# A change to a kernel

A Trainium2 kernel in Tile. Each change is traced through the code before it is run; then its result is given, and at the end why.

## The inputs

From the reference program:

~~~python
D_MODEL = 1024
BATCH = 1
SEQ = 512
DEPTH = 2
GRID_W = 64
CTX_LEN = 256
N_MIXERS = 4
HEAD_DIM = 64
ATTN_SCALE = HEAD_DIM ** -0.5
ROPE_THETA = 10000.0
NORM_EPS = 1e-6
Q_BLOCK = 128
N_MOD = 6
DA_HEADS = D_MODEL // (2 * HEAD_DIM)
NA_HEADS = D_MODEL // HEAD_DIM
NA_ROWS_MAX = 8
NA_COLS = 16
LRU_WIDTH = D_MODEL
LRU_BLOCK = 256
LRU_BLOCKS = LRU_WIDTH // LRU_BLOCK
LRU_CONV = 4
LRU_C = 8.0
GQA_Q_HEADS = D_MODEL // HEAD_DIM
GQA_KV_HEADS = GQA_Q_HEADS // 4
D_FF = 4 * D_MODEL
kernel_name = 'hybrid_interleaved_diffusion_block'
~~~

The reference program's inputs, by name, type and shape:

~~~text
x: float32 [1, 512, 1024]
c: float32 [1, 1024]
ctx: float32 [1, 256, 1024]
c_ctx: float32 [1024]
norm1_g: float32 [2, 1024]
norm2_g: float32 [2, 1024]
w_mod: float32 [2, 1024, 6144]
b_mod: float32 [2, 6144]
w_mlp1: float32 [2, 1024, 4096]
w_mlp2: float32 [2, 4096, 1024]
a_w_qkv: float32 [1, 1024, 3072]
a_q_norm_g: float32 [1, 64]
a_k_norm_g: float32 [1, 64]
a_lambda_q1: float32 [1, 64]
a_lambda_k1: float32 [1, 64]
a_lambda_q2: float32 [1, 64]
a_lambda_k2: float32 [1, 64]
a_subln_g: float32 [1, 128]
a_w_o: float32 [1, 1024, 1024]
b_w_qkv: float32 [1, 1024, 3072]
b_q_norm_g: float32 [1, 64]
b_k_norm_g: float32 [1, 64]
b_rpb: float32 [1, 16, 15, 31]
b_w_o: float32 [1, 1024, 1024]
c_w_in: float32 [0, 1024, 2048]
c_conv_w: float32 [0, 4, 1024]
c_conv_b: float32 [0, 1024]
c_fwd_w_a: float32 [0, 4, 256, 256]
c_fwd_b_a: float32 [0, 1024]
c_fwd_w_x: float32 [0, 4, 256, 256]
c_fwd_b_x: float32 [0, 1024]
c_fwd_lam: float32 [0, 1024]
c_bwd_w_a: float32 [0, 4, 256, 256]
c_bwd_b_a: float32 [0, 1024]
c_bwd_w_x: float32 [0, 4, 256, 256]
c_bwd_b_x: float32 [0, 1024]
c_bwd_lam: float32 [0, 1024]
c_w_o: float32 [0, 1024, 1024]
d_w_qkv: float32 [0, 1024, 1536]
d_q_norm_g: float32 [0, 64]
d_k_norm_g: float32 [0, 64]
d_w_o: float32 [0, 1024, 1024]
~~~

## The kernel

This version passes the check below. Parts that the changes do not touch are left out, as marked.

~~~python
import math
from contextlib import ExitStack, contextmanager
import numpy as np
import concourse.bass as bass
import concourse.tile as tile
from concourse import mybir
from concourse.masks import make_identity
F32 = mybir.dt.float32
F32R = mybir.dt.float32r
AF = mybir.ActivationFunctionType
ALU = mybir.AluOpType
AX = mybir.AxisListType.X
PSUM = bass.MemoryType.PSUM
DRAM = bass.MemoryType.DRAM
P = 128
D = 1024
KT = 8
NCTX = 256
NLAT = 512
T = NCTX + NLAT
NT = T // P
HEADS0 = 8
GROUPS1 = 8
NFF = 32
EPS = 1e-6
LAM_INIT = 0.8 - 0.6 * math.exp(-0.3 * 0)
NEG = -1e30
# ... lines 28 to 38 stand in the diff
PS_ATTN1 = dict(B=2, S=3, A=3)
PS_MLP1 = dict(D0=1, A=2, B=2, D1=1)
PASSES = ((0, 0), (0, 1), (1, 0))
class Block:
    def __init__(self, tc, ctx, a):
        self.tc = tc
        self.nc = tc.nc
        self.a = a
        self.n = 0
        pool = lambda name, bufs, **kw: ctx.enter_context(tc.tile_pool(name=name, bufs=bufs, **kw))
        self.const = pool("const", 1)
        self.wpool = pool("wpool", 5)
# ... lines 51 to 57 stand in the diff
    def pst(self, tag, shape=(P, 512)):
        self.n += 1
        return self.psum[tag].tile(list(shape), F32, tag=tag, name=f"P{tag}{self.n}", bufs=self.pbufs[tag])
    @contextmanager
    def psum_phase(self, name, **banks):
        with ExitStack() as st:
            self.psum, self.pbufs = {}, {}
            for tag, n in banks.items():
                self.psum[tag] = st.enter_context(
                    self.tc.tile_pool(name=name + tag, bufs=n, space=PSUM, reuse_waits="tile"))
                self.pbufs[tag] = n
            yield
# ... lines 70 to 72 left out
    def wload(self, src, n, tile=None, eng=None):
        nc = self.nc
        raw = self.rpool.tile([P, 1024], F32, tag="R", name=self._name("R"))[:, :n]
        nc.sync.dma_start(raw, src)
        w = tile
        if w is None:
            w = self.wpool.tile([P, 2, 1024], F32R, tag="W", name=self._name("W"))
        nc.scalar.activation(w[:, 0, :n], raw, AF.Copy)
        (eng or nc.gpsimd).tensor_sub(w[:, 1, :n], raw, w[:, 0, :n].bitcast(F32))
        return w
    def mod_load(self, l, n, early=False):
        src = self.a["wmod"][l, n]
        if early:
            w = self.wpool.tile([P, 2048], F32, tag="W", name=self._name("W"))
            self.nc.sync.dma_start(w, src)
            ws = [w]
        else:
            ws = [self.rpool.tile([P, 1024], F32, tag="R", name=self._name("R")) for s in range(2)]
            for s in range(2):
                self.nc.sync.dma_start(ws[s], src[:, 1024 * s:1024 * s + 1024])
        return l, n, [w[:, o:o + 256] for w in ws for o in range(0, w.shape[1], 256)]
    def setup(self):
        nc, a, c = self.nc, self.a, self.const
        self.ident = c.tile([P, P], F32, name="ident")
        make_identity(nc, self.ident)
        cv = c.tile([P, KT, 2], F32, name="cv")
        nc.sync.dma_start(cv, a["cv"])
        self.sel = c.tile([P, 32], F32, name="sel")
        nc.scalar.dma_start(self.sel, a["sel"])
        self.bT = c.tile([P, 2, 6, KT], F32, name="bT")
        nc.scalar.dma_start(self.bT, a["bmodT"])
        self.gT = c.tile([P, 2, 2, KT], F32, name="gT")
# ... lines 105 to 110 stand in the diff
        nc.scalar.activation(e, cv, AF.Exp, scale=-1.0)
        nc.vector.tensor_scalar_add(e, e, 1.0)
        r = self.sbt('SA', [P, KT, 2])
        nc.vector.reciprocal(r, e)
        nc.vector.tensor_mul(self.silu[:, :, 0:2], cv, r)
        self.mA = c.tile([P, 2, 2, KT, 2], F32, name="mA")
        self.mB = c.tile([P, 2, 2, KT, 2], F32, name="mB")
        self.gates = self.dram.tile([2, 2, 2, D], F32, name="gates")
    def load_layer0(self):
        nc, a, c = self.nc, self.a, self.const
        g = self.sbt('Y', [P, 4, 64])
        nc.scalar.dma_start(g, a["again"].rearrange("(o r) d -> o r d", o=1).to_broadcast([P, 4, 64]))
        cs = self.sbt('N', [P, 2, 4, 64])
        nc.scalar.dma_start(cs, a["rope"])
        lv = self.sbt('Y', [P, 4, 64])
        nc.scalar.dma_start(lv, a["alam"].rearrange("(o r) d -> o r d", o=1).to_broadcast([P, 4, 64]))
# ... lines 127 to 129 left out
    def setup_layer0(self, g, cs, lv):
        nc, c = self.nc, self.const
        nc.vector.tensor_scalar_mul(g[:, 0:2, :], g[:, 0:2, :], 0.125)
        self.rope = self.sbt('C4', [P, 4, 2, 2, 64])
        for s in range(2):
            for qk in range(2):
                nc.vector.tensor_mul(
                    self.rope[:, :, s, qk, :], cs[:, s, :, :],
                    g[:, 2 * qk + s:2 * qk + s + 1, :].to_broadcast([P, 4, 64]))
        self.cgain = c.tile([P, 2, 64], F32, name="cgain")
        nc.vector.tensor_copy(self.cgain, g[:, 0:4:2, :])
        pr = self.sbt('Y', [P, 2, 64])
        nc.vector.tensor_mul(pr, lv[:, 0:4:2, :], lv[:, 1:4:2, :])
        s2 = self.sbt('SA', [P, 2])
        nc.vector.tensor_reduce(s2, pr, op=ALU.add, axis=AX)
        e2 = self.sbt('SA', [P, 2])
        nc.scalar.activation(e2, s2, AF.Exp)
# ... lines 147 to 150 left out
        self.oT0 = self.dram.tile([HEADS0, P, T], F32, name="oT0")
    def setup_layer1(self):
        nc, a, c = self.nc, self.a, self.const
        bg = self.sbt('SA', [P, 2])
        nc.scalar.dma_start(bg, a["bgain"])
        self.gqk = c.tile([P, 1], F32, name="gqk")
        nc.vector.tensor_scalar(self.gqk, bg[:, 0:1], bg[:, 1:2], 0.125, op0=ALU.mult, op1=ALU.mult)
        self.mask = self.sbt('C4', [P, 3, 256])
        nc.scalar.dma_start(self.mask, a["mask"])
        self.oT1 = self.dram.tile([GROUPS1, P, NLAT], F32, name="oT1")
        self.x2 = self.dram.tile([4, P, D], F32, name="x2")
    def mod_chunk(self, l, n, raws):
        nc = self.nc
        sec, qtr = n // 4, n % 4
        ps = self.pst('A')
        for kt in range(KT):
            q = kt % 4
            nc.tensor.matmul(ps[32 * q:32 * q + 32, 0:256], self.silu[:, kt, :], raws[kt],
                             start=kt < 4, stop=kt >= 4)
        sb = self.sbt('T', [P, 256])
        nc.scalar.activation(sb, ps[:, 0:256], AF.Copy)
        if sec in (2, 5):
            nc.tensor.matmul(ps[0:32, 256:512], self.sel, sb, start=True, stop=True)
            br = self.sbt('T', [2, 256])
            nc.scalar.dma_start(
                br, self.a["bmod"][l, sec:sec + 1, 256 * qtr:256 * qtr + 256].to_broadcast([2, 256]))
# ... lines 177 to 183 left out
        ks = slice(2 * qtr, 2 * qtr + 2)
        bias = self.bT[:, l, sec, ks, None].to_broadcast([P, 2, 2])
        src = ps[:, 256:260].rearrange("p (k s) -> p k s", s=2)
        if sec % 3 == 0:
            nc.vector.tensor_add(self.mB[:, l, norm, ks, :], src, bias)
        else:
            t = self.sbt('SQ', [P, 2, 2])
            nc.vector.tensor_add(t, src, bias)
            nc.vector.scalar_tensor_tensor(
# ... lines 193 to 200 stand in the diff
    def normed(self, halves):
        nc = self.nc
        xn = self.sbt('N', [P, D])
        ss = self.sbt('SA', [P, 2])
        for i, h in enumerate(halves):
            nc.scalar.activation(xn[:, 512 * i:512 * i + 512], h, AF.Square, scale=1.0 / 32.0,
                                 accum_out=ss[:, i:i + 1])
        s1 = self.sbt('SA', [P, 1])
        nc.vector.tensor_add(s1, ss[:, 0:1], ss[:, 1:2])
        r = self.rstd(s1, 1, 'SA')
        for i, h in enumerate(halves):
            nc.vector.tensor_scalar_mul(xn[:, 512 * i:512 * i + 512], h, r[:, 0:1])
        return xn
    def modulated(self, xns, tiles, l, norm, hT, tag):
        nc = self.nc
        s = 1 if tiles[0] < 2 else 0
        n = P * len(tiles)
        cols = slice(P * tiles[0], P * tiles[0] + n)
        per = {'S': 6, 'D': 4, 'S1': 2, 'B1': 2}[tag]
        bank = None
        for kt in range(KT):
            if kt % per == 0:
                bank = self.pst(tag[0], (P, 256 * per))
                for k in range(kt, min(kt + per, KT)):
                    for j, xn in enumerate(xns):
                        o = 256 * (k - kt) + P * j
                        nc.tensor.transpose(bank[:, o:o + P], xn[:, P * k:P * k + P], self.ident)
            ps = bank[:, 256 * (kt % per):]
            f = self.sbt('Y', [P, n])
            nc.scalar.activation(f, ps[:, :n], AF.Identity, bias=self.mB[:, l, norm, kt, s:s + 1],
                                 scale=self.mA[:, l, norm, kt, s:s + 1])
            nc.vector.tensor_copy(hT[kt][:, 0, cols], f)
            nc.vector.tensor_sub(hT[kt][:, 1, cols], f, hT[kt][:, 0, cols].bitcast(F32))
    def normed_early(self, xs):
        nc = self.nc
        tiles = []
        for i in range(NT):
            x = self.sbt('Q', [P, D])
            nc.sync.dma_start(x, xs[i])
            tiles.append(x)
        xnT = [self.sbt('EX'[j % 2], [P, 2, T]) for j in range(4)]
        for i, x in enumerate(tiles):
            junk = self.sbt('N', [P, D])
            ss = self.sbt('SA', [P, 1])
            nc.scalar.activation(junk, x, AF.Square, scale=1.0 / 32.0, accum_out=ss[:, 0:1])
            r = self.rstd(ss, 1, 'SA')
            nc.vector.tensor_scalar_mul(x, x, r[:, 0:1])
            for hf in range(2):
                ps = self.pst('A')
                for j in range(4):
                    nc.tensor.transpose(ps[:, P * j:P * j + P], x[:, P * (4 * hf + j):P * (4 * hf + j) + P], self.ident)
                for u in range(2):
                    dst = xnT[2 * hf + u][:, :, P * i:P * i + P]
                    src = ps[:, 256 * u:256 * u + 256].rearrange("p (k c) -> p k c", k=2)
                    if u == 0:
                        nc.scalar.activation(dst, src, AF.Copy)
                    else:
                        nc.vector.tensor_copy(dst, src)
        return xnT
    def first_head(self, xnT, mods):
        nc = self.nc
        hT, accs = [], {}
        for i in range(NT):
            accs[i] = self.pst(f"Q{i}")
        w = {}
        def modulate_pair(kp):
            for _ in range(2):
                mods.load(True)
            w[kp] = self.wload(self.a["wqa"][0, kp], 768)
            for _ in range(2):
                mods.chunk()
            for kt in (2 * kp, 2 * kp + 1):
                h = self.sbt('H', [P, 2, T], F32R)
                f = xnT[kt // 2][:, kt % 2, :]
                for s, cols in ((0, slice(NCTX, T)), (1, slice(0, NCTX))):
                    nc.vector.tensor_scalar(f[:, cols], f[:, cols], self.mA[:, 0, 0, kt, s:s + 1],
                                            self.mB[:, 0, 0, kt, s:s + 1], op0=ALU.mult, op1=ALU.add)
                    nc.scalar.activation(h[:, 0, cols], f[:, cols], AF.Copy)
                    eng = nc.vector if kt % 2 == 0 else nc.gpsimd
                    eng.tensor_sub(h[:, 1, cols], f[:, cols], h[:, 0, cols].bitcast(F32))
                hT.append(h)
        modulate_pair(0)
        for kp in range(4):
            if kp + 1 < 4:
                modulate_pair(kp + 1)
            for i in range(NT):
                for kt in (2 * kp, 2 * kp + 1):
                    for p, (x, y) in enumerate(PASSES):
                        o = 384 * (kt % 2)
# ... lines 290 to 317 stand in the diff
        lo, hi = slice(0, 64), slice(64, 128)
        for m, (a, b) in enumerate(((lo, hi), (hi, lo))):
            if gain is None:
                nc.scalar.activation(q[a, m, cols], ps[a], AF.Copy)
                nc.vector.tensor_sub(q[b, m, cols], ps[a], q[a, m, cols].bitcast(F32))
            else:
                nc.scalar.activation(q[a, m, cols], ps[a], AF.Copy, scale=gain[a])
                nc.vector.scalar_tensor_tensor(q[b, m, cols], ps[a], gain[a], q[a, m, cols].bitcast(F32),
                                               op0=ALU.mult, op1=ALU.subtract)
    def k_split(self, ps, kh, kl, cols):
        nc = self.nc
        lo, hi = slice(0, 64), slice(64, 128)
        for m, (a, b) in enumerate(((lo, hi), (hi, lo))):
# ... lines 331 to 347 stand in the diff
            eng = nc.vector if accs and i in (2, 4) else nc.gpsimd
            y = ys[i] = xn.rearrange("p (c m) d -> p c m d", m=2)
            if i < 2:
                eng.tensor_mul(y, y, self.cgain[:, :, None, :].to_broadcast([P, 2, 2, 64]))
            else:
                t2 = self.sbt('Y', [P, 2, 2, 64])
                tab = self.rope[:, i - 2]
                sw = y.rearrange("p c m (a b) -> p (c m) a b", b=2)[:, :, :, ::-1]
                for c in range(2):
                    eng.tensor_mul(
                        t2[:, c].rearrange("p m (a b) -> p m a b", b=2), sw[:, 2 * c:2 * c + 2],
                        tab[:, 1, c, None, :].to_broadcast([P, 2, 64]).rearrange("p m (a b) -> p m a b", b=2))
                eng.tensor_mul(y, y, tab[:, 0, :, None, :].to_broadcast([P, 2, 2, 64]))
                eng.tensor_add(y, y, t2)
        def turn(i):
            ps = self.pst('A' if accs else 'C')
            for j in range(2):
                y = ys.pop(i + j)
                for c in range(2):
                    o = 256 * c + P * j
                    nc.tensor.transpose(ps[:, o:o + P], y[:, c].rearrange("p m d -> p (m d)"), self.ident)
# ... lines 369 to 380 stand in the diff
        nc = self.nc
        q, kh, kl, v = qkv
        oT = self.sbt('N', [P, T])
        late = []
        def turn(i, on):
# ... lines 386 to 392 stand in the diff
            ps = self.pst('S', (P, 1536))
            for m in range(2):
                s = ps[:, T * m:T * m + nk]
                for c0, c1 in ((0, 256),) if i < 2 else ((0, 512), (512, 768)) if m == 0 else ((0, 256), (256, 768)):
                    for p, k in enumerate((kh, kl)):
                        nc.tensor.matmul(s[:, c0:c1], q[:, m, P * i:P * i + P], k[:, m, c0:c1],
                                         start=p == 0, stop=p == 1)
            for m in range(2):
                s = ps[:, T * m:T * m + nk]
                mx = self.sbt('SA', [P, 1])
                nc.vector.tensor_reduce(mx, s, op=ALU.max, axis=AX, negate=True)
                nc.scalar.activation(e[:, m, :nk], s, AF.Exp, bias=mx[:, 0:1], accum_out=sm[:, m:m + 1])
            r = self.sbt('SA', [P, 2])
            nc.vector.reciprocal(r, sm)
            cf = self.sbt('SA', [P, 1])
# ... lines 408 to 415 stand in the diff
                for j in range(n):
                    nc.tensor.transpose(ps[:, P * j:P * j + P], e[:, 0, P * (c + j):P * (c + j) + P], self.ident)
# ... lines 418 to 423 stand in the diff
                nc.tensor.matmul(po[:, :256], wT[:, x, P * kt:P * kt + P], v[:, kt].rearrange("p a d -> p (a d)"),
                                 start=(x, kt) == jobs[0], stop=(x, kt) == jobs[-1])
            o = self.sbt('O', [P, P])
            nc.scalar.activation(o, po[:, 128:256], AF.Copy, scale=r[:, 0:1])
            nc.vector.scalar_tensor_tensor(o, po[:, 0:128], r[:, 0:1], o, op0=ALU.mult, op1=ALU.add)
            so = self.sbt('SO', [P, 1])
# ... lines 430 to 439 stand in the diff
            nc.scalar.dma_start(self.oT0[h], oT)
        else:
            last.append(oT)
    def bias1(self, g):
        nc = self.nc
        b = self.sbt('X', [P, 2, 3, 256])
        rpb = self.a["rpb"]
        for m in range(2):
            for j in range(3):
                off = RPB_MARGIN + (2 * g + m) * RPB_HEAD + 16 - WIN_OFF[j] - 31
                nc.sync.dma_start(b[:, m, j, :],
                                  bass.AP(tensor=rpb.tensor, offset=off, ap=[[1, 16], [32, 8], [1, 256]]))
            for j in range(3):
                nc.gpsimd.tensor_add(b[:, m, j], b[:, m, j], self.mask[:, j])
# ... lines 454 to 468 stand in the diff
            nc.vector.tensor_sub(v[:, i, :, 1, :], av, v[:, i, :, 0, :].bitcast(F32))
        def turn(i0):
            ps = self.pst('A')
            for j in range(2):
                f = xs.pop(i0 + j).rearrange("p a d -> p (a d)")
                if i0:
                    nc.tensor.transpose(ps[:, 256 + P * j:256 + P * j + P], f[:, 0:P], self.ident)
                    f = f[:, P:]
                nc.tensor.transpose(ps[:, P * j:P * j + P], f[:, 0:P], self.ident)
# ... lines 478 to 488 stand in the diff
            nc.gpsimd.tensor_copy(vm[64:128, j], v[64:128, 2 + j].bitcast(F32))
        yield
    def attend1(self, g, qkv, last=None):
        nc = self.nc
        q, kh, kl, v, vm = qkv
# ... lines 494 to 556 stand in the diff
            g = self.sbt('N', [P, D])
            self.nc.sync.dma_start(g, self.gates[l, which, s:s + 1, :].to_broadcast([P, D]))
            out[s] = g
        return out
    def project(self, l, wo, oT, last, t0, xsrc, tag_o, tag_h, tag_p, out):
        nc = self.nc
        ntok = T - P * t0
        oHL = []
        def split(st, eng):
            u = self.sbt(tag_o, [P, 2, ntok], F32R)
# ... lines 567 to 578 stand in the diff
            nc.vector.tensor_add(x, src, t)
        w0 = []
        for h in range(KT - 1):
            if h % 2 == 0:
                w0.append(self.wload(wo[0, h // 2], 1024, eng=(nc.vector, nc.gpsimd)[h // 2 % 2]))
# ... lines 584 to 596 stand in the diff
            yield
        split(last[0], nc.vector)
        w1 = [self.wload(wo[1, s], 1024) for s in range(4)]
        nx = 2 * (NT - t0)
        xu = [self.sbt('EX'[j % 2], [P, 3, 512]) for j in range((nx + 2) // 3)]
        xh = {(i, n): xu[(2 * (i - t0) + n) // 3][:, (2 * (i - t0) + n) % 3, :] for i in range(t0, NT) for n in range(2)}
        for i in range(t0, NT):
            ps = self.pst('A')
            part(ps, w0, i, (KT - 1,))
            gated(ps, xh[i, 0], i, 0, x0[(i - t0) // 3][:, (i - t0) % 3, :])
        hT = [self.sbt(tag_h, [P, 2, T], F32R) for _ in range(KT)]
        out.extend((xh, hT))
        for i in range(t0, NT):
            nc.sync.dma_start(xh[i, 1], xsrc(i)[:, 512:1024])
            ps = self.pst('A')
            part(ps, w1, i, range(KT))
            gated(ps, xh[i, 1], i, 1, xh[i, 1])
            if i % 2 == 1:
                xns = [self.normed([xh[j, 0], xh[j, 1]]) for j in (i - 1, i)]
                self.modulated(xns, (i - 1, i), l, 1, hT, tag_p)
    def mlp(self, l, t0, xh, hT, tag, mid, done, side):
        nc = self.nc
        a = self.a
        ntok = T - P * t0
        c0 = P * t0
        halves = ((0, 384, 0), (384, 768, 512)) if t0 == 0 else ((256, 768, 0),)
        nx = 2 * (NT - t0)
        acc = [self.sbt(tag, [P, 3, 512]) for _ in range((nx + 2) // 3)]
        gate = self.load_gates(l, 1, (0, 1) if t0 == 0 else (0,))
        def up(c):
            w = [self.wload(a["w1"][l, c, s], 1024) for s in range(2)]
            hid = []
            for f in range(2):
                ps = self.pst(f'D{f}', (P, 1024))
                cuts = [(o, o + 256, o - c0) for o in range(c0, T, 256)] if c == 0 else halves
                for b0, b1, at in cuts:
                    for kt in range(KT):
                        for p, (x, y) in enumerate(PASSES):
                            o = 256 * (kt % 4) + P * f
                            nc.tensor.matmul(ps[:, at:at + b1 - b0], w[kt // 4][:, x, o:o + P],
                                             hT[kt][:, y, b0:b1],
                                             start=(kt == 0 and p == 0), stop=(kt == KT - 1 and p == 2))
                r = self.sbt('N', [P, ntok])
# ... lines 640 to 646 left out
                nc.scalar.activation(u[:, 0, :], r, AF.Copy)
# ... lines 648 to 650 left out
        def blend():
            for i in range(t0, NT):
                for n in range(2):
                    j = 2 * (i - t0) + n
                    av = acc[j // 3][:, j % 3, :]
                    nc.vector.tensor_mul(av, av, gate[1 if i < 2 else 0][:, 512 * n:512 * n + 512])
                    (nc.gpsimd, nc.vector)[n].tensor_add(xh[i, n], xh[i, n], av)
        def down(cs, hid, end):
            w = [self.wload(a["w2"][l, 2 * c + f], 1024) for c in cs for f in range(2)]
            if end:
                mid()
            for i in range(t0, NT):
                for n in range(2):
                    ps = self.pst('A' if end else 'AB'[n])
                    for f, hd in enumerate(hid):
                        for p, (x, y) in enumerate(PASSES):
                            nc.tensor.matmul(ps, hd[:, x, P * i - c0:P * i - c0 + P], w[f][:, y, 512 * n:512 * n + 512],
                                             start=(f == 0 and p == 0), stop=(f == len(hid) - 1 and p == 2))
                    j = 2 * (i - t0) + n
                    av = acc[j // 3][:, j % 3, :]
                    if end:
                        t = self.sbt('T', [P, 512])
# ... lines 673 to 678 left out
                if end:
                    done(i)
        nc_ = NFF // 2
        hid = up(0)
        for c in range(nc_ - 2):
            nxt = up(c + 1)
# ... lines 685 to 687 left out
            hid = nxt
        hid += up(nc_ - 1)
        blend()
        down((nc_ - 2, nc_ - 1), hid, True)
class Mods:
    def __init__(self, b, todo):
        self.b, self.todo, self.ready = b, todo, []
    def load(self, early=False):
        if self.todo:
            self.ready.append(self.b.mod_load(*self.todo.pop(0), early))
    def chunk(self):
# ... lines 699 to 705 stand in the diff
            mods.chunk()
        elif s.isupper():
            for _ in streams[s.lower()]:
                pass
        else:
            next(streams[s], None)
def hybrid_block(tc, a, out):
    nc = tc.nc
    with ExitStack() as ctx:
        b = Block(tc, ctx, a)
        b.setup()
        xs = a["xin"].rearrange("(t p) d -> t p d", p=P)
        first = [(0, 4 * s + q) for q in range(4) for s in (0, 1)]
        mods = Mods(b, first + [(0, n) for n in range(8, 24)] + [(1, n) for n in range(24)])
        cur, last, done = [], [], []
        with b.psum_phase("ps0", **PS_HEAD0):
            tabs = b.load_layer0()
            xnT = b.normed_early(xs)
            hT, accs = b.first_head(xnT, mods)
            b.setup_layer0(*tabs)
            w = b.load_qkv(a["wqa"], 1)
            for _ in b.qkv0(None, hT, cur, accs):
# ... lines 728 to 741 stand in the diff
            hT1 = [b.sbt('Q', [P, 2, T], F32R) for _ in range(KT)]
            def done0(i):
                if i >= 2:
                    for n in range(2):
                        nc.scalar.dma_start(b.x2[i - 2][:, 512 * n:512 * n + 512], xh[i, n])
                if i % 2 == 1:
                    xx = [b.normed([xh[j, 0], xh[j, 1]]) for j in (i - 1, i)]
# ... lines 749 to 773 stand in the diff
                for n in range(2):
                    nc.scalar.dma_start(out[P * (i - 2):P * (i - 1), 512 * n:512 * n + 512], xh1[i, n])
            b.mlp(1, 2, xh1, hT3, 'Q', lambda: None, done1, lambda: None)
def _c(a):
    return np.ascontiguousarray(a)
def lay_out(i):
    g = {k: np.asarray(v) for k, v in i.items()}
    lat = g["x"].reshape(8, 64, D).transpose(1, 0, 2).reshape(NLAT, D)
# ... lines 782 to 791 left out
    ang = np.concatenate([row[:, None] * inv, col[:, None] * inv], axis=1).astype(np.float32)
    cos, sin = np.cos(ang), np.sin(ang)
    rope = np.stack([np.repeat(cos, 2, axis=1), np.stack([-sin, sin], axis=-1).reshape(NLAT, 64)])
# ... lines 795 to 800 left out
    for j, st in enumerate((np.maximum(qc - 8, 0), qc, np.minimum(qc + 8, 16))):
        mask[:, j] = np.where((kc >= st) & (kc < st + 16), 0.0, NEG).astype(np.float32)[:, None, :]
    return {
        "xin": _c(np.concatenate([g["ctx"][0], lat])),
        "cv": _c(np.stack([g["c"][0], g["c_ctx"]], axis=-1).reshape(KT, P, 2).transpose(1, 0, 2)),
        "sel": sel,
        "bmodT": _c(g["b_mod"].reshape(2, 6, KT, P).transpose(3, 0, 1, 2)),
        "bmod": _c(g["b_mod"].reshape(2, 6, D)),
        "normT": _c(np.stack([g["norm1_g"], g["norm2_g"]]).reshape(2, 2, KT, P).transpose(3, 0, 1, 2)),
        "wmod": _c(g["w_mod"].reshape(2, KT, P, 24, 256).transpose(0, 3, 2, 1, 4).reshape(2, 24, P, 2048)),
# ... lines 811 to 815 left out
        "woa": proj(g["a_w_o"][0]),
        "w1": _c(g["w_mlp1"].reshape(2, 2, 4, P, 16, 256).transpose(0, 4, 1, 3, 2, 5).reshape(2, 16, 2, P, 1024)),
        "w2": _c(g["w_mlp2"].reshape(2, NFF, P, D)),
        "bgain": _c(np.stack([np.tile(g["b_q_norm_g"][0], 2), np.tile(g["b_k_norm_g"][0], 2)], axis=-1)),
        "mask": _c(mask.reshape(P, 3, 256)[:, :, ::-1]),
        "rpb": rpb,
        "wqb": heads(g["b_w_qkv"][0]),
        "wob": proj(g["b_w_o"][0]),
# ... lines 824 to 838 left out
~~~

## The check

Each version is built for the chip and then run in the instruction-level simulator with its race detector on. The run must end, and the outputs must be finite and agree with the reference within bounds. A version can fail by a data race, a semaphore race, a deadlock, NaN or inf, wrong values, a read of memory that it has not written, or a refusal by the build. The simulator fills memory that was never written with NaN and refuses most reads of bytes that still belong to an earlier tile. Tile gives a tile its slot at its first write; tiles of one tag take their slots in the order in which the code first writes them, while other ready work may be reordered; a deadlock over slots is found when the kernel is built.

## Change 1, to the kernel above

~~~diff
--- before.py
+++ after.py
@@ -28,11 +28,16 @@
 RPB_MARGIN = 32
 RPB_HEAD = 15 * 32
 WIN_OFF = (0, -8, -16)
-ORD_FIRST = "aa"
-ORD_HEAD = "qlalmqmaqqaqbqqbqaAQ"
-ORD_OUT0 = "lmlmaqaqaqAQ"
-ORD_GROUP = "qaqqaqaqaqAQ"
-ORD_OUT1 = "aqaqaqaAQ"
+ORD_HEAD = "aa qq aa q p q l a q a q m l a qq a q aaa q m aaa qq a q b a q aa"
+ORD_OUT0 = "q l aaaa p a m l a m a q a q aaa q aaa qq a q a qq aa Q"
+ORD_FIRST1 = "qqqqqqqqqqqq rr q a"
+ORD_GROUP = "qq a q a qq a a q a q a aa qqq a a r q a r b"
+ORD_GROUP7 = "qq a q a qq a a q a q a aa l qqq a a m q a b"
+ORD_OUT1 = "q a l a m a l aa m a q aa q a q a qq a l m Q"
+MODS_LATE = 4
+ATT0 = ((0, 1), (1, 0), (2, 0), (1, 1), (2, 1), (0, 2), (0, 3), (1, 2), (2, 2), (0, 4), (1, 3), (2, 3),
+        (0, 5), (1, 4), (2, 4), (1, 5), (2, 5))
+ATT1 = ((0, 1), (1, 0), (2, 0), (0, 2), (1, 1), (2, 1), (0, 3), (1, 2), (2, 2), (1, 3), (2, 3))
 PS_HEAD0 = dict(A=2, Q2=1, Q0=1, Q1=1, Q3=1, Q4=1, Q5=1)
 PS_ATTN0 = dict(C=1, B=2, A=2, S=1)
 PS_MLP0 = dict(D0=1, D1=1, A=2, B=2)
@@ -51,7 +56,7 @@
         self.rpool = pool("rpool", 2)
         self.sb = pool("sb", 1)
         self.dram = pool("dram", 1, space=DRAM)
-    BUFS = {"H": 8, "Q": 8, "E": 2, "X": 2, "N": 4, "Y": 7, "O": 4, "T": 2, "SQ": 12, "SA": 12, "SO": 8, "V": 1, "C4": 1}
+    BUFS = {"H": 8, "Q": 8, "E": 2, "X": 2, "N": 4, "Y": 6, "O": 4, "T": 2, "SQ": 12, "SA": 12, "SO": 8, "V": 1, "C4": 1}
     def sbt(self, tag, shape, dt=F32):
         self.n += 1
         return self.sb.tile(shape, dt, tag=tag, name=f"{tag}{self.n}", bufs=self.BUFS[tag])
@@ -105,6 +110,10 @@
         nc.scalar.dma_start(self.gT, a["normT"])
         self.half = c.tile([P, 32], F32, name="half")
         nc.vector.memset(self.half, -0.5)
+        self.one = c.tile([P, 1], F32, name="one")
+        nc.vector.memset(self.one, 1.0)
+        self.sq = c.tile([P, 4, 65], F32, name="sq")
+        nc.vector.memset(self.sq, EPS)
         self.silu = c.tile([P, KT, 32], F32, name="silu")
         nc.vector.memset(self.silu, 0.0)
         e = self.sbt('SA', [P, KT, 2])
@@ -193,8 +202,10 @@
                 self.mA[:, l, norm, ks, :], t, 1.0, self.gT[:, norm, l, ks, None].to_broadcast([P, 2, 2]),
                 op0=ALU.add, op1=ALU.mult)
     def rstd(self, ss, n, tag):
-        nc = self.nc
-        nc.vector.tensor_scalar_add(ss, ss, EPS)
+        self.nc.vector.tensor_scalar_add(ss, ss, EPS)
+        return self.power(ss, n, tag)
+    def power(self, ss, n, tag):
+        nc = self.nc
         r = self.sbt(tag, [P, n])
         nc.gpsimd.tensor_tensor(r, ss, self.half[:, :n], op=ALU.pow)
         return r
@@ -290,28 +301,25 @@
                         nc.tensor.matmul(accs[i][:, :384], hT[kt][:, x, P * i:P * i + P], w[kp][:, y, o:o + 384],
                                          start=(kt == 0 and p == 0), stop=(kt == KT - 1 and p == 2))
         return hT, accs
-    def qkv_matmul(self, w, hT, i, c0, n):
-        nc = self.nc
-        acc = self.pst('A')
-        for kt in range(KT):
+    def qkv_matmul(self, acc, half, w, hT, i, c0, n):
+        nc = self.nc
+        for kt in range(4 * half, 4 * half + 4):
             for p, (x, y) in enumerate(PASSES):
                 o = 384 * (kt % 2) + c0
                 nc.tensor.matmul(acc[:, :n], hT[kt][:, x, P * i:P * i + P], w[kt // 2][:, y, o:o + n],
                                  start=(kt == 0 and p == 0), stop=(kt == KT - 1 and p == 2))
-        return acc
     def qk_normed(self, acc, ns):
         nc = self.nc
         n = 64 * ns
         raw = self.sbt('Y', [P, n])
         nc.scalar.activation(raw, acc[:, :n], AF.Copy)
-        sq = self.sbt('Y', [P, n])
-        nc.scalar.activation(sq, raw, AF.Square, scale=0.125)
+        xn = raw.rearrange("p (a b) -> p a b", b=64)
+        nc.scalar.activation(self.sq[:, :ns, 0:64], xn, AF.Square, scale=0.125)
         ss = self.sbt('SQ', [P, ns])
-        nc.vector.tensor_reduce(ss, sq.rearrange("p (a b) -> p a b", b=64), op=ALU.add, axis=AX)
-        r = self.rstd(ss, ns, 'SQ')
-        xn = raw.rearrange("p (a b) -> p a b", b=64)
-        nc.vector.tensor_mul(xn, xn,
-                             r[:, :, None].to_broadcast([P, ns, 64]))
+        nc.vector.tensor_reduce(ss, self.sq[:, :ns], op=ALU.add, axis=AX)
+        r = self.power(ss, ns, 'SQ')
+        nc.vector.scalar_tensor_tensor(xn, xn, 1.0, r[:, :, None].to_broadcast([P, ns, 64]),
+                                       op0=ALU.mult, op1=ALU.mult)
         return xn
     def q_split(self, ps, q, cols, gain=None):
         nc = self.nc
@@ -331,17 +339,16 @@
             nc.scalar.activation(kh[a, m, cols], ps[a], AF.Copy)
             nc.vector.tensor_sub(kl[a, m, cols], ps[a], kh[a, m, cols].bitcast(F32))
             nc.scalar.activation(kh[b, m, cols], ps[a], AF.Copy)
-            nc.vector.tensor_copy(kl[b, m, cols], kl[a, m, cols].bitcast(F32))
+            nc.gpsimd.tensor_copy(kl[b, m, cols], kl[a, m, cols].bitcast(F32))
     def load_qkv(self, w, g):
         return [self.wload(w[g, s], 768) for s in range(4)]
     def qkv0(self, w, hT, out, accs=None, tag='Q'):
         nc = self.nc
+        v = self.sbt(tag, [P, NT, 2, P], F32R)
         q, kh, kl = (self.sbt(tag, [P, 2, T], F32R) for _ in range(3))
-        v = self.sbt(tag, [P, NT, 2, P], F32R)
         out.extend((q, kh, kl, v))
         ys = {}
-        def tile_(i):
-            acc = accs[i] if accs else self.qkv_matmul(w, hT, i, 0, 384)
+        def tile_(i, acc):
             xn = self.qk_normed(acc, 4)
             nc.scalar.activation(v[:, i, 0, :], acc[:, 256:384], AF.Copy)
             nc.vector.tensor_sub(v[:, i, 1, :], acc[:, 256:384], v[:, i, 0, :].bitcast(F32))
@@ -369,12 +376,22 @@
             cols = slice(P * i, P * i + 256)
             self.q_split(ps[:, 0:256], q, cols)
             self.k_split(ps[:, 256:512], kh, kl, cols)
-        for i, t in ((0, None), (1, None), (2, 0), (3, None), (4, 2), (5, None)):
-            tile_(i)
-            yield
-            if t is not None:
-                turn(t)
+        if accs:
+            for i, t in ((0, None), (1, None), (2, 0), (3, None), (4, 2), (5, 4)):
+                tile_(i, accs[i])
+                if t is not None:
+                    turn(t)
+            return
+        for i in range(NT):
+            acc = self.pst('A')
+            for half in range(2):
+                self.qkv_matmul(acc, half, w, hT, i, 0, 384)
+                if half == 1:
+                    tile_(i, acc)
                 yield
+                if (i, half) in ((3, 0), (4, 1)):
+                    turn(0 if i == 3 else 2)
+                    yield
         turn(4)
         yield
     def attend0(self, h, qkv, last=None):
@@ -386,7 +403,7 @@
             pt = self.pst('B')
             nc.tensor.transpose(pt[:, :P], on, self.ident)
             nc.scalar.activation(oT[:, P * i:P * i + P], pt[:, :P], AF.Copy, scale=self.subg[:, 0:1])
-        for i in range(NT):
+        def scores(i):
             nk = NCTX if i < 2 else T
             e = self.sbt('E', [P, 2, T])
             sm = self.sbt('SA', [P, 2])
@@ -408,8 +425,11 @@
             nc.vector.tensor_scalar(cf, r[:, 1:2], sm[:, 0:1], self.neglam[:, 0:1], op0=ALU.mult, op1=ALU.mult)
             nc.vector.scalar_tensor_tensor(e[:, 0, :nk], e[:, 1, :nk], cf[:, 0:1], e[:, 0, :nk],
                                            op0=ALU.mult, op1=ALU.add)
-            wT = self.sbt('X', [P, 2, T], F32R)
-            nkt = nk // P
+            soft[i] = e, r
+        def turned(i):
+            nkt = 2 if i < 2 else NT
+            e = soft[i][0]
+            wT = wTs[i] = self.sbt('X', [P, 2, T], F32R)
             for c in range(0, nkt, 3):
                 ps = self.pst('B')
                 n = min(3, nkt - c)
@@ -418,6 +438,9 @@
                 cc = slice(P * c, P * (c + n))
                 nc.scalar.activation(wT[:, 0, cc], ps[:, :P * n], AF.Copy)
                 nc.vector.tensor_sub(wT[:, 1, cc], ps[:, :P * n], wT[:, 0, cc].bitcast(F32))
+        def weigh(i):
+            nkt = 2 if i < 2 else NT
+            wT, r = wTs.pop(i), soft.pop(i)[1]
             po = self.pst('B')
             jobs = [(x, kt) for c in range(0, nkt, 3) for x in range(2) for kt in range(c, min(c + 3, nkt))]
             for x, kt in jobs:
@@ -430,10 +453,16 @@
             on = self.sbt('O', [P, P])
             nc.scalar.activation(on, o, AF.Square, scale=1.0 / math.sqrt(128.0), accum_out=so[:, 0:1])
             ro = self.rstd(so, 1, 'SO')
-            nc.vector.tensor_scalar_mul(on, o, ro[:, 0:1])
+            nc.vector.scalar_tensor_tensor(on, o, ro[:, 0:1], self.one[:, 0:1].to_broadcast([P, P]),
+                                           op0=ALU.mult, op1=ALU.mult)
             late.append((i, on))
             if len(late) > 1:
                 turn(*late.pop(0))
+        soft, wTs = {}, {}
+        scores(0)
+        yield
+        for stage, i in ATT0:
+            (scores, turned, weigh)[stage](i)
             yield
         turn(*late.pop(0))
         if last is None:
@@ -454,15 +483,13 @@
         return b
     def qkv1(self, w, hT, out, tag='H'):
         nc = self.nc
+        v = self.sbt(tag, [P, NT, 2, 2, 64], F32R)
         q = self.sbt(tag, [P, 2, NLAT], F32R)
         kh, kl = (self.sbt(tag, [P, 2, T], F32R) for _ in range(2))
-        v = self.sbt(tag, [P, NT, 2, 2, 64], F32R)
         vm = self.sbt('V', [P, 2, 2, 2, 64], F32R)
         out.extend((q, kh, kl, v, vm))
         xs = {}
-        def tile_(i):
-            c0 = 128 if i < 2 else 0
-            acc = self.qkv_matmul(w, hT, i, c0, 384 - c0)
+        def tile_(i, acc, c0):
             xs[i] = self.qk_normed(acc, 2 if i < 2 else 4)
             av = acc[:, 256 - c0:384 - c0].rearrange("p (m d) -> p m d", m=2)
             nc.scalar.activation(v[:, i, :, 0, :], av, AF.Copy)
@@ -478,11 +505,18 @@
             if i0:
                 self.q_split(ps[:, 256:512], q, slice(P * i0 - 256, P * i0), gain=self.gqk)
             self.k_split(ps[:, :256], kh, kl, slice(P * i0, P * i0 + 256))
-        for i, t in ((0, None), (1, None), (2, 0), (3, None), (4, 2), (5, None)):
-            tile_(i)
-            yield
-            if t is not None:
-                turn(t)
+        for i in range(NT):
+            acc = self.pst('A')
+            c0 = 128 if i < 2 else 0
+            for half in range(2):
+                self.qkv_matmul(acc, half, w, hT, i, c0, 384 - c0)
+                if half == 1:
+                    tile_(i, acc, c0)
+                if half == 1 or i > 1:
+                    yield
+                if (i, half) in ((3, 0), (4, 1)):
+                    turn(0 if i == 3 else 2)
+                    yield
         turn(4)
         for j in range(2):
             nc.gpsimd.tensor_copy(vm[0:64, j], v[0:64, 4 + j].bitcast(F32))
@@ -494,63 +528,77 @@
         oT = self.sbt('T', [P, NLAT])
         starts = (0, 64, 192, 256)
         bias = self.bias1(g)
-        for jp in range(2):
-            for m in range(2):
-                e = self.sbt('E', [P, 2, 576])
-                sm = self.sbt('SA', [P, 2])
-                for jj in range(2):
-                    j = 2 * jp + jj
-                    s = self.pst('S')
-                    for c0, src in ((0, 0), (256, 256 + starts[j])):
-                        for p, k in enumerate((kh, kl)):
-                            nc.tensor.matmul(s[:, c0:c0 + 256], q[:, m, P * j:P * j + P],
-                                             k[:, m, src:src + 256], start=p == 0, stop=p == 1)
-                    win = s[:, 256:512].rearrange("p (c r) -> p r c", r=8)
-                    nc.vector.tensor_add(win, win, bias[:, m, j if j < 2 else j - 1].rearrange(
-                        "p (r c) -> p r c", r=8)[:, ::-1, ::-1])
-                    mx = self.sbt('SA', [P, 1])
-                    nc.vector.tensor_reduce(mx, s, op=ALU.max, axis=AX, negate=True)
-                    nc.scalar.activation(e[:, jj, 0:512], s, AF.Exp, bias=mx[:, 0:1], accum_out=sm[:, jj:jj + 1])
-                r = self.sbt('SA', [P, 2])
-                nc.vector.reciprocal(r, sm)
-                for jj in range(2):
-                    nc.vector.tensor_scalar_mul(e[:, jj, 0:512], e[:, jj, 0:512], r[:, jj:jj + 1])
-                jm = 1 - jp
-                nc.vector.tensor_copy(e[:, jm, 512:576], e[:, jm, 256:320])
-                blocks = [(0, 0), (1, 0), (0, 128), (1, 128)]
-                if jp == 0:
-                    blocks += [(0, 384), (1, 320), (0, 256), (1, 448)]
-                    tiles = [3, 2]
-                else:
-                    blocks += [(0, 320), (1, 256), (1, 384), (0, 448)]
-                    tiles = [4, 5]
-                pT = [self.sbt('N', [P, 2, 512], F32R) for _ in range(2)]
-                for hb in range(2):
-                    ps = self.pst('B')
-                    for b in range(4):
-                        jj, c = blocks[4 * hb + b]
-                        nc.tensor.transpose(ps[:, P * b:P * b + P], e[:, jj, c:c + P], self.ident)
-                    nc.scalar.activation(pT[hb][:, 0, :], ps, AF.Copy)
-                    nc.vector.tensor_sub(pT[hb][:, 1, :], ps, pT[hb][:, 0, :].bitcast(F32))
-                one, mixc = (0, 1) if jp == 0 else (1, 0)
-                jobs = [(v[:, 0, m], 0, 0, 256, 0), (v[:, 1, m], 0, 256, 256, 0),
-                        (v[:, tiles[0], m], 1, 0, 256, 0),
-                        (v[:, tiles[1], m], 1, 256, 128, 128 * one), (vm[:, jp, m], 1, 384, 128, 128 * mixc)]
-                po = self.pst('B')
-                for n_, (vt, hb, src, n, dst) in enumerate(jobs):
-                    for x in range(2):
-                        nc.tensor.matmul(po[:, dst:dst + n], vt.rearrange("p a d -> p (a d)"),
-                                         pT[hb][:, x, src:src + n],
-                                         start=(n_ == 0 and x == 0), stop=(n_ == 4 and x == 1))
-                a, b = ((slice(0, 64), slice(64, 128)) if m == 0 else (slice(64, 128), slice(0, 64)))
-                cols = slice(256 * jp, 256 * jp + 256)
-                nc.scalar.activation(oT[a, cols], po[b, :256], AF.Copy)
-                nc.vector.tensor_add(oT[a, cols], po[a, :256], oT[a, cols])
+        units = [(jp, m) for jp in range(2) for m in range(2)]
+        soft, pTs = {}, {}
+        def scores(u):
+            jp, m = units[u]
+            e = soft[u] = self.sbt('E', [P, 2, 576])
+            sm = self.sbt('SA', [P, 2])
+            for jj in range(2):
+                j = 2 * jp + jj
+                s = self.pst('S')
+                for c0, src in ((0, 0), (256, 256 + starts[j])):
+                    for p, k in enumerate((kh, kl)):
+                        nc.tensor.matmul(s[:, c0:c0 + 256], q[:, m, P * j:P * j + P],
+                                         k[:, m, src:src + 256], start=p == 0, stop=p == 1)
+                win = s[:, 256:512].rearrange("p (c r) -> p r c", r=8)
+                nc.vector.tensor_add(win, win, bias[:, m, j if j < 2 else j - 1].rearrange(
+                    "p (r c) -> p r c", r=8)[:, ::-1, ::-1])
+                mx = self.sbt('SA', [P, 1])
+                nc.vector.tensor_reduce(mx, s, op=ALU.max, axis=AX, negate=True)
+                nc.scalar.activation(e[:, jj, 0:512], s, AF.Exp, bias=mx[:, 0:1], accum_out=sm[:, jj:jj + 1])
+            r = self.sbt('SA', [P, 2])
+            nc.vector.reciprocal(r, sm)
+            for jj in range(2):
+                nc.vector.tensor_scalar_mul(e[:, jj, 0:512], e[:, jj, 0:512], r[:, jj:jj + 1])
+            jm = 1 - jp
+            nc.vector.scalar_tensor_tensor(e[:, jm, 512:576], e[:, jm, 256:320], 1.0,
+                                           self.one[:, 0:1].to_broadcast([P, 64]), op0=ALU.mult, op1=ALU.mult)
+        def turned(u):
+            jp, m = units[u]
+            e = soft.pop(u)
+            blocks = [(0, 0), (1, 0), (0, 128), (1, 128)]
+            if jp == 0:
+                blocks += [(0, 384), (1, 320), (0, 256), (1, 448)]
+            else:
+                blocks += [(0, 320), (1, 256), (1, 384), (0, 448)]
+            pT = pTs[u] = [self.sbt('N', [P, 2, 512], F32R) for _ in range(2)]
+            for hb in range(2):
+                ps = self.pst('B')
+                for b in range(4):
+                    jj, c = blocks[4 * hb + b]
+                    nc.tensor.transpose(ps[:, P * b:P * b + P], e[:, jj, c:c + P], self.ident)
+                nc.scalar.activation(pT[hb][:, 0, :], ps, AF.Copy)
+                nc.vector.tensor_sub(pT[hb][:, 1, :], ps, pT[hb][:, 0, :].bitcast(F32))
+        def weigh(u):
+            jp, m = units[u]
+            pT = pTs.pop(u)
+            tiles = [3, 2] if jp == 0 else [4, 5]
+            one, mixc = (0, 1) if jp == 0 else (1, 0)
+            jobs = [(v[:, 0, m], 0, 0, 256, 0), (v[:, 1, m], 0, 256, 256, 0),
+                    (v[:, tiles[0], m], 1, 0, 256, 0),
+                    (v[:, tiles[1], m], 1, 256, 128, 128 * one), (vm[:, jp, m], 1, 384, 128, 128 * mixc)]
+            po = self.pst('B')
+            for n_, (vt, hb, src, n, dst) in enumerate(jobs):
+                for x in range(2):
+                    nc.tensor.matmul(po[:, dst:dst + n], vt.rearrange("p a d -> p (a d)"),
+                                     pT[hb][:, x, src:src + n],
+                                     start=(n_ == 0 and x == 0), stop=(n_ == 4 and x == 1))
+            a, b = ((slice(0, 64), slice(64, 128)) if m == 0 else (slice(64, 128), slice(0, 64)))
+            cols = slice(256 * jp, 256 * jp + 256)
+            nc.scalar.activation(oT[a, cols], po[b, :256], AF.Copy)
+            nc.vector.tensor_add(oT[a, cols], po[a, :256], oT[a, cols])
+        scores(0)
+        yield
+        for stage, u in ATT1:
+            (scores, turned, weigh)[stage](u)
+            if (stage, u) != ATT1[-1]:
                 yield
         if last is None:
             nc.scalar.dma_start(self.oT1[g], oT)
         else:
             last.append(oT)
+        yield
     def load_gates(self, l, which, types):
         out = {}
         for s in types:
@@ -567,12 +615,12 @@
             nc.scalar.activation(u[:, 0, :], st, AF.Copy)
             eng.tensor_sub(u[:, 1, :], st, u[:, 0, :].bitcast(F32))
             oHL.append(u)
-        def part(ps, w, i, hs):
+        def part(ps, w, i, hs, first=True, final=True):
             c = P * (i - t0)
             for h in hs:
                 for p, (x, y) in enumerate(PASSES):
                     nc.tensor.matmul(ps, oHL[h][:, x, c:c + P], w[h // 2][:, y, 512 * (h % 2):512 * (h % 2) + 512],
-                                     start=(h == hs[0] and p == 0), stop=(h == hs[-1] and p == 2))
+                                     start=(first and h == hs[0] and p == 0), stop=(final and h == hs[-1] and p == 2))
         def gated(ps, x, i, n, src):
             t = self.sbt('T', [P, 512])
             nc.vector.tensor_mul(t, ps, gate[1 if i < 2 else 0][:, 512 * n:512 * n + 512])
@@ -584,13 +632,16 @@
             st = self.sbt('N', [P, ntok])
             nc.sync.dma_start(st, oT[h])
             split(st, nc.vector if h % 3 == 0 and h else nc.gpsimd)
+        yield
         gate = self.load_gates(l, 0, (0, 1) if t0 == 0 else (0,))
         x0 = [self.sbt(tag_h, [P, 3, 512], F32) for _ in range((NT - t0 + 2) // 3)]
         for i in range(t0, NT):
             x = x0[(i - t0) // 3][:, (i - t0) % 3, :]
             nc.sync.dma_start(x, xsrc(i)[:, 0:512])
             ps = self.pst('A')
-            part(ps, w0, i, range(KT - 1))
+            part(ps, w0, i, range(4), final=False)
+            yield
+            part(ps, w0, i, range(4, KT - 1), first=False)
             gated(ps, x, i, 0, x)
             yield
         while not last:
@@ -699,7 +750,7 @@
         if self.ready:
             self.b.mod_chunk(*self.ready.pop(0))
 def run(mods, order, **streams):
-    for s in order:
+    for s in order.replace(" ", ""):
         if s == "l":
             mods.load()
         elif s == "m":
@@ -728,14 +779,15 @@
                 pass
         with b.psum_phase("psA", **PS_ATTN0):
             att = b.attend0(0, cur)
-            run(mods, ORD_FIRST, a=att)
+            run(mods, "a", a=att)
+            ahead = iter(())
             for h in range(1, HEADS0):
                 nxt = []
                 qkv = b.qkv0(w if h == 1 else b.load_qkv(a["wqa"], h), hT, nxt)
                 att2 = b.attend0(h, nxt, last if h + 1 == HEADS0 else None)
-                run(mods, ORD_HEAD, q=qkv, a=att, b=att2)
-                att = att2
-            run(mods, ORD_OUT0, a=att, q=b.project(0, a["woa"], b.oT0, last, 0, lambda i: xs[i], 'H', 'Q', 'S', done))
+                run(mods, ORD_HEAD, q=qkv, a=att, b=att2, p=ahead)
+                att, ahead = att2, qkv
+            run(mods, ORD_OUT0, a=att, p=ahead, q=b.project(0, a["woa"], b.oT0, last, 0, lambda i: xs[i], 'H', 'Q', 'S', done))
             xh, hT2 = done
         with b.psum_phase("psB", **PS_MLP0):
             b.setup_layer1()
@@ -749,25 +801,28 @@
                     b.modulated(xx, (i - 1, i), 1, 0, hT1, 'B1')
             w1 = []
             def sideB():
-                mods.load(True)
-                mods.chunk()
+                if len(mods.todo) > MODS_LATE:
+                    mods.load(True)
+                    mods.chunk()
             def mid0():
                 for s in range(4):
                     t = b.sbt('H', [P, 2, T], F32R)
                     w1.append(b.wload(a["wqb"][0, s], 768, t))
             b.mlp(0, 0, xh, hT2, 'H', mid0, done0, sideB)
         with b.psum_phase("psC", **PS_ATTN1):
+            cur, nxt, last = [], [], []
+            qkv, att = b.qkv1(w1, hT1, cur), b.attend1(0, cur)
+            nqkv = b.qkv1(b.load_qkv(a["wqb"], 1), hT1, nxt)
+            run(mods, ORD_FIRST1, q=qkv, r=nqkv, a=att)
+            for g in range(1, GROUPS1):
+                att2 = b.attend1(g, nxt, last if g + 1 == GROUPS1 else None)
+                qkv, nqkv, nxt = nqkv, None, []
+                if g + 1 < GROUPS1:
+                    nqkv = b.qkv1(b.load_qkv(a["wqb"], g + 1), hT1, nxt)
+                run(mods, ORD_GROUP if nqkv else ORD_GROUP7, q=qkv, r=nqkv, a=att, b=att2)
+                att = att2
             cur = []
-            run(mods, "Q", q=b.qkv1(w1, hT1, cur))
-            for g in range(GROUPS1):
-                nxt, last = [], [] if g + 1 == GROUPS1 else None
-                att = b.attend1(g, cur, last)
-                if last is None:
-                    w = b.load_qkv(a["wqb"], g + 1)
-                    run(mods, ORD_GROUP, a=att, q=b.qkv1(w, hT1, nxt))
-                else:
-                    run(mods, ORD_OUT1, a=att, q=b.project(1, a["wob"], b.oT1, last, 2, lambda i: b.x2[i - 2], 'Q', 'H', 'S1', nxt))
-                cur = nxt
+            run(mods, ORD_OUT1, a=att, q=b.project(1, a["wob"], b.oT1, last, 2, lambda i: b.x2[i - 2], 'Q', 'H', 'S1', cur))
             xh1, hT3 = cur
         with b.psum_phase("psD", **PS_MLP1):
             def done1(i):
~~~

### Trace

1. The hunks in order.
 - Constants: new order strings, `MODS_LATE`, `ATT0`, `ATT1`.
 - `BUFS`: Y 7 to 6.
 - `setup`: const tiles `one` [P,1] and `sq` [P,4,65].
 - `rstd` is split into an EPS add and `power`.
 - `qkv_matmul` takes `acc` and `half`. `qk_normed` uses `self.sq` and `scalar_tensor_tensor`.
 - `k_split`: one copy moves to GpSimd.
 - `qkv0`, `qkv1`: `v` is declared first, bank A stays open over a yield, and `turn` is placed later.
 - `attend0`, `attend1`: split into scores, turned, weigh (tags E, X, N, SA; banks S, B).
 - `project`: an extra yield and a split `part`.
 - `sideB` stops at four remaining chunks. The psA and psC drivers interleave generators (tags H, Q, V, W, R).

2. Norm. Does EPS still arrive once? `memset(self.sq, EPS)` fills all 65 columns. The Square writes only 0:64 with scale 0.125, so the 65-wide reduce gives sum/64 + EPS. Column 64 is never rewritten, and a 2-slice call reads `[:, :2]`, which is filled. The shared tile is tracked for RAW and WAR. `one` is memset before any use and multiplies by 1.0. All operands are SBUF, fp32, starting at partition 0.

3. Space. Bytes per partition: W 40960, R 8192, H and Q 98304, E and X 24576, N 16384, Y 6144, O 2048, T 4096, SQ/SA/SO about 1408, V 2048, C4 4096, together 208256. The older constants add about 3400 to 3500. `sq` is 1040 (1056 padded) and `one` at most 32. The total is about 212800 against about 208 KiB. Net growth is +1088 − 1024 = 64 bytes at most. It fits, with a very narrow margin; lines 147 to 150 are not printed.

4. `k_split`. `nc.gpsimd.tensor_copy(kl[b...], kl[a...])` is SBUF to SBUF, so no PSUM operand is involved. It moves 64 partitions across halves. The writer of `kl[a]` is a Vector subtraction, so Tile adds a semaphore. The Trainium skill (GPSIMD Engine Reference) gives cores 16 partitions each and warns about reads of what another core wrote; here the producer is Vector. It does not say a shifted output start is refused. This stays a small doubt.

5. `qkv0` schedule. The non-`accs` generator yields 15 times: tile 0 at 2, tile 1 at 4, tile 2 at 6, turn(0) at 8, tile 3 at 9, tile 4 at 11, turn(2) at 12, tile 5 at 14, turn(4) at 15. `ORD_HEAD` has 14 q, so turn(4) is left for the next run's `p`. Does attention read K too early? `b` stands after q13 and runs scores(0), needing columns 0:256, written at q8. In the next run the sixth `a` is scores(2), needing all 768 columns, and `p` precedes the fifth `a`. For h=1, `accs` ran every turn and `ahead` is empty. No early read.

6. `attend0` ends. `ORD_HEAD` has 18 a; 17 jobs plus the tail make 18, so `oT0[h]` is stored within the run. `ORD_OUT0` also has 18. Its first q reads `oT0[0..6]`, and head 6 finished before. Its 7 H tiles replace `hT`, whose last matmul was q14 of head 7; the outstanding `p` reads no `hT`.

7. Slots in psA.
 - E (2): scores(5) precedes turned(4), two live; `b` comes after turned(4), with only e5 live, again two.
 - X: one `wT` at a time.
 - Y (6): ys {2,3,4} plus t2 make 4; across heads {4,5} plus one.
 - N (4): oT and two gates, later two gates and the `normed` pair.
 - Q: 4 of head 7 plus 2 of `x0`.
 - A (2): an open acc plus one chunk; turn uses C.
 All counts fit.

8. R. Late mod loads hold both R slots from `l` to `m`. Is there a `wload` between? In `ORD_HEAD` (`l a q a q m l ... m`) none: `load_qkv` comes before the run. In `ORD_OUT0` the first q does `w0`, then `l`; `w1` falls in Q after the last m. `ORD_GROUP7` and `ORD_OUT1` likewise. Mod count: 8 + 14 + 2 = 24 for layer 0; the late four of layer 1 go 1 in `ORD_GROUP7` and 3 in `ORD_OUT1`. They are section 5, read by `load_gates(1, 1)` later.

9. `qkv1` has 13 yields: tiles 0 and 1 at 1 and 2, turn(0) at 6, turn(2) at 10, last matmul at 12, turn(4) and `vm` at 13. `ORD_FIRST1` gives 12 q, two r, then the 13th. `w1` sits in 4 H slots and group 0 in 4; group 1's `v` is first written at r, after `w1`'s last read. In `ORD_GROUP`, 11 q finish group g. At the first r, group g−1 keeps only `v`, because scores(3) was the 7th a: 1 + 4 + 1 = 6 of 8. A: two accs plus a turn, 3 of 3 at most.

10. W. At the loop head `load_qkv(g + 1)` wants 4 W tiles while group g still holds 4 of 5. Is this a cycle? The waiting copies need group g's matmuls for i = 2..5, emitted later. Those need `hT1`, their own W, A, H and Y, none held behind the new weights. R holds two raws, and group g asks for no R. The r matmuls follow group g's last matmul at q10. The wait resolves, since ready work may pass it.

11. V (1 slot). q11 writes `vm` of g while a11, weigh(3), still reads `vm` of g−1 and is emitted after. Does weigh(3) need the new `vm`? It reads `pTs`, old `v`, old `vm`, bank B and oT. The new copy waits for it, and `b` reads no `vm`. No cycle, and tracking prevents an overwrite.

12. T (2). During `m` in `ORD_GROUP7` and `ORD_OUT1`, attend1's oT holds at most one slot. `sb` is last read by the `sel` matmul, then `br` takes the other. Lines 177 to 183 are left out; the printed lines need two. N in attend1: pT pair, gate, one transient: 4. E: two.

13. Accumulation. `part(..., final=False)` then `first=False` gives one start at h=0 and one stop at h=6 in the same private bank. `qkv_matmul` starts at kt 0 and stops at kt 7. A tile in another A slot is another bank, so no `has_written` clear crosses. In `attend1` the blocks, jobs and columns match the removed lines, and 11 a run all entries plus the store of oT1.

14. Forecast. No printed line yields a cycle, early read or changed value. The riskiest accesses are the V overwrite and the W prefetch, closed by weigh(3) and group g's matmuls needing nothing behind them. Smaller doubts are the narrow space margin and the shifted GpSimd copy. A pass is expected.

Verdict before the run: it passes the check (chance of passing: 77 in 100).

### Result

The version passed the check.

## Why change 1 passed

A near version read memory that it had not written, or went out of bounds:

~~~text
RuntimeError: Attempt to read data for psum tensor PA1317_6151 (id: 339) accessed memory that's potentially conflicting with
  - PA1300_6073 (line 65, 
~~~

From that version to this one:

~~~diff
--- before.py
+++ after.py
@@ -616,11 +616,10 @@
             eng.tensor_sub(u[:, 1, :], st, u[:, 0, :].bitcast(F32))
             oHL.append(u)
-        def part(ps, w, i, hs, end=KT - 1):
+        def part(ps, w, i, hs, first=True, final=True):
             c = P * (i - t0)
-            first = 0 if hs[0] else hs[0]
             for h in hs:
                 for p, (x, y) in enumerate(PASSES):
                     nc.tensor.matmul(ps, oHL[h][:, x, c:c + P], w[h // 2][:, y, 512 * (h % 2):512 * (h % 2) + 512],
-                                     start=(h == first and p == 0), stop=(h == end and p == 2))
+                                     start=(first and h == hs[0] and p == 0), stop=(final and h == hs[-1] and p == 2))
         def gated(ps, x, i, n, src):
             t = self.sbt('T', [P, 512])
@@ -641,7 +640,7 @@
             nc.sync.dma_start(x, xsrc(i)[:, 0:512])
             ps = self.pst('A')
-            part(ps, w0, i, range(4), KT - 2)
+            part(ps, w0, i, range(4), final=False)
             yield
-            part(ps, w0, i, range(4, KT - 1), KT - 2)
+            part(ps, w0, i, range(4, KT - 1), first=False)
             gated(ps, x, i, 0, x)
             yield
~~~

The easiest place to break was the bank flags in `part`, now called in four shapes. A split tile calls `range(4)` with `final=False`, which starts at h=0, then `range(4, KT - 1)` with `first=False`, which stops at h=6. The later call `part(ps, w0, i, (KT - 1,))` opens a fresh A tile; by the defaults `first and h == hs[0]` it starts at h=7 and also stops there.

The near version had `first = 0 if hs[0] else hs[0]`, which is 0 for every range. The split pair was right, but the lone h=7 call never met `h == first`, so no matmul in that tile carried `start`. The message says that reading `PA1317_6151` touches memory of `PA1300_6073`, an earlier A tile. The reader is likely that first h=7 matmul, accumulating onto the slot's old contents; the message names no instruction. The deciding rule is in the Trainium skill (PSUM page): a matmul without the first flag adds wherever the written bit is set. On a chip that would give wrong sums without an error; not run.

The trace in hindsight. The forecast was right. Step 13 decides it, but only in part: it follows "one start at h=0 and one stop at h=6" and leaves out the third caller, `(KT - 1,)`, the one the near version broke. The yields (15 and 13), the 14 q and 18 a, the 24 chunks and the byte total recount as written. Step 3 leaned on unprinted lines 147 to 150 and step 12 on 177 to 183; step 10 leaned on ready work passing the waiting copies. The pass settles for the checker the space margin, the W prefetch and the shifted GpSimd copy; for the chip it does not settle the shifted GpSimd copy.

To carry over. When a helper that sets matmul start and stop flags is changed so that one accumulation can be split, evaluate both flags for every caller, the unsplit ones and the single-index one included: unless the tile is first memset to 0, each new PSUM tile's first matmul needs its start.
